# A change to a kernel

A Trainium2 kernel in Tile. Each change is traced through the code before it is run; then its result is given, and at the end why.

## The inputs

From the reference program:

~~~python
D_MODEL = 2048
BATCH = 1
SEQ = 256
DEPTH = 1
MIX_WIDTH = D_MODEL
GDN_HEADS = 8
GDN_HEAD_DIM = 128
GDN_WIDTH = GDN_HEADS * GDN_HEAD_DIM
GDN_CONV = 4
GDN_CHUNK = 64
MOBA_HEADS = 8
MOBA_HEAD_DIM = (MIX_WIDTH - GDN_WIDTH) // MOBA_HEADS
MOBA_WIDTH = MOBA_HEADS * MOBA_HEAD_DIM
MOBA_BLOCK = 256
MOBA_TOPK = 3
MOBA_Q_CHUNK = 32
ROPE_DIM = MOBA_HEAD_DIM // 4
ROPE_THETA = 500000.0
D_FF = 256 * ((8 * D_MODEL // 3 + 255) // 256)
N_MOD = 9
NORM_EPS = 1e-6
IN_COLS = 4 * GDN_WIDTH + 2 * GDN_HEADS + 3 * MOBA_WIDTH
kernel_name = "hymba_gdn_moba_macaron_adaln_block"
_drawn_inputs = setup_inputs
def setup_inputs(seed: int = 0) -> dict:
    key = jax.random.key(seed)
    ks = jax.random.split(key, 24)
    f32 = jnp.float32
    def dense(k, fan_in, shape, gain=1.0):
        return jax.random.normal(k, shape, f32) * (gain * fan_in ** -0.5)
    def gain_vec(k, n):
        return 1.0 + 0.1 * jax.random.normal(k, (DEPTH, n), f32)
    x = jax.random.normal(ks[0], (BATCH, SEQ, D_MODEL), f32)
    c = jax.random.normal(ks[1], (BATCH, D_MODEL), f32)
    w_ada = dense(ks[2], D_MODEL, (DEPTH, D_MODEL, N_MOD * D_MODEL), 0.5)
    b_ada = 0.02 * jax.random.normal(ks[3], (DEPTH, N_MOD * D_MODEL), f32)
    ffn1_pre_g = gain_vec(ks[4], D_MODEL)
    ffn1_post_g = gain_vec(ks[5], D_MODEL)
    ffn1_w_gate = dense(ks[6], D_MODEL, (DEPTH, D_MODEL, D_FF))
    ffn1_w_up = dense(ks[7], D_MODEL, (DEPTH, D_MODEL, D_FF))
    ffn1_w_down = dense(ks[8], D_FF, (DEPTH, D_FF, D_MODEL))
    mix_pre_g = gain_vec(ks[9], D_MODEL)
    mix_post_g = gain_vec(ks[10], D_MODEL)
    w_in = dense(ks[11], D_MODEL, (DEPTH, D_MODEL, IN_COLS))
    gdn_conv_w = dense(ks[12], GDN_CONV, (DEPTH, GDN_CONV, 3 * GDN_WIDTH))
    gdn_a_log = jnp.log(jax.random.uniform(ks[13], (DEPTH, GDN_HEADS), f32, 1.0, 16.0))
    dt = jnp.exp(jax.random.uniform(ks[14], (DEPTH, GDN_HEADS), f32, math.log(1e-3), math.log(1e-1)))
    gdn_dt_bias = dt + jnp.log(-jnp.expm1(-dt))
    gdn_norm_g = gain_vec(ks[15], GDN_HEAD_DIM)
    w_out = dense(ks[16], MIX_WIDTH, (DEPTH, MIX_WIDTH, D_MODEL))
    ffn2_pre_g = gain_vec(ks[17], D_MODEL)
    ffn2_post_g = gain_vec(ks[18], D_MODEL)
    ffn2_w_gate = dense(ks[19], D_MODEL, (DEPTH, D_MODEL, D_FF))
    ffn2_w_up = dense(ks[20], D_MODEL, (DEPTH, D_MODEL, D_FF))
    ffn2_w_down = dense(ks[21], D_FF, (DEPTH, D_FF, D_MODEL))
    return {"x": x, "c": c, "w_ada": w_ada, "b_ada": b_ada,
            "ffn1_pre_g": ffn1_pre_g, "ffn1_post_g": ffn1_post_g,
            "ffn1_w_gate": ffn1_w_gate, "ffn1_w_up": ffn1_w_up, "ffn1_w_down": ffn1_w_down,
            "mix_pre_g": mix_pre_g, "mix_post_g": mix_post_g, "w_in": w_in,
            "gdn_conv_w": gdn_conv_w, "gdn_a_log": gdn_a_log, "gdn_dt_bias": gdn_dt_bias,
            "gdn_norm_g": gdn_norm_g, "w_out": w_out,
            "ffn2_pre_g": ffn2_pre_g, "ffn2_post_g": ffn2_post_g,
            "ffn2_w_gate": ffn2_w_gate, "ffn2_w_up": ffn2_w_up, "ffn2_w_down": ffn2_w_down}
def setup_inputs(seed=0):
    import zlib
    import numpy as np
    out = dict(_drawn_inputs(seed))
    spreads = {}
    factors = {'ffn1_post_g': 3.39, 'ffn2_pre_g': 2.877, 'ffn2_post_g': 3.993}
    for name, (base, spread) in spreads.items():
        noise = np.random.default_rng([zlib.crc32(name.encode()), seed]).standard_normal(out[name].shape)
        drawn = base * np.exp(spread * noise) if base else spread * noise
        out[name] = jnp.asarray(drawn.astype(out[name].dtype))
    for name, factor in factors.items():
        out[name] = (out[name] * factor).astype(out[name].dtype)
    return out
~~~

## The kernel

This version passes the check below. Parts that the changes do not touch are left out, as marked.

~~~python
from contextlib import ExitStack, nullcontext
import numpy as np
import concourse.bass as bass
import concourse.bacc as bacc
import concourse.tile as tile
from concourse import bass_utils, mybir
# ... lines 7 to 12 stand in the diff
PSUM = bass.MemoryType.PSUM
P = 128
SEQ = 256
NT = SEQ // P
D = 2048
KC = D // P
NF = 5632 // 512
PARTS = (range(0, 4), range(4, 8), range(8, NF))
W2 = 2 * P
EPS = 1e-6
SCALE = 128.0 ** -0.5
NEG = -1e30
MAGIC1 = float(0x5F3759DF)
MAGIC = float(0x5F3759DF - (3 << 23) - (1 << 31))
LEAD = 14
STEPS = ((0, 2), (2, 5), (5, 8), (8, 12), (12, 16))
FIRST = 2
DRAIN, EARLY = 2, 1
FILL1, FILL2, FILL3 = 0.52, 0.78, 0.2
RB, WB = 4, 4
NB4, NB2 = 7, 12
WARM = 18
APART = 2
OFF = 48
LAG_G, LAG_ROWS, LAG_SUMS = 6, 2, 4
BANKS6 = ["acc"] * 4 + ["mix"] * 2
LEVELS = (2, 4, 8, 16, 32, 64)
C_Z, C_AB, C_MQ, C_MK, C_MV = 3072, 4096, 4112, 5136, 6160
def constants():
    i = np.arange(P)
    f = np.float32
    c = {}
    c["ident"] = np.eye(P)
    c["ones"] = np.ones((P, P))
    c["tri"] = (i[:, None] <= i[None, :])
    c["emask"] = np.where(i[:, None] <= i[None, :], 0.0, NEG)
    c["m1"] = ((i[None, :] % 2 == 1) & (i[:, None] == i[None, :] - 1))
    for s in LEVELS:
        c[f"m{s}"] = ((i[:, None] // s) % 2 == 1) & (i[None, :] // s == i[:, None] // s - 1)
    sm = np.where(i[None, :] <= i[:, None], 0.0, NEG)
    c["smask"] = np.concatenate([sm, np.zeros((P, P)), sm], axis=1)
    inv = 500000.0 ** (-np.arange(0, 32, 2, dtype=np.float32) / np.float32(32))
# ... lines 55 to 67 stand in the diff
        self.nc, self.tc, self.dr = nc, tc, dr
        self.jobs, self.credit = [], 0.0
        self.queues = ([], [], [])
        self.done = {}
    def step(self):
        for q in self.queues:
            while q:
                if next(q[0], True):
                    q.pop(0)
# ... lines 77 to 81 left out
    def split(self, src, hi, lo):
        self.nc.scalar.copy(hi, src)
        self.nc.vector.tensor_tensor(lo, src, hi.bitcast(F32), op=ALU.subtract)
    def wtile(self, src):
        rows, cols = src.shape
        n, h = rows // P, 1024 // cols
        out = []
        for k in range(0, n, h):
            m = min(h, n - k)
            t = self.rawp.tile([P, h, cols], F32, name="raw", tag="raw")[:, :m]
            self.nc.sync.dma_start(t, src[k * P:(k + m) * P].rearrange("(c p) n -> p c n", p=P))
            hi = self.wp.tile([P, h, cols], F32R, name="whi", tag="whi")[:, :m]
            lo = self.wp.tile([P, h, cols], F32R, name="wlo", tag="wlo")[:, :m]
            self.split(t, hi, lo)
            out.append((hi, lo))
# ... lines 97 to 103 left out
    def unit(self, acc, rows, src, col, stat, pair=False):
        rows = list(rows)
        groups = [[r] for r in rows[:-2]] + ([rows[-2:]] if pair else [[r] for r in rows[-2:]])
        for g in groups:
            ws = [self.wtile(src[r * 512:(r + 1) * 512, col:col + 512]) for r in g]
            for t in range(NT):
                s = slice(t * P, (t + 1) * P)
                for r, w in zip(g, ws):
                    for c in range(4):
                        hi, lo = stat(r * 4 + c)
                        self.mm = self.prod(acc[t], (hi[:, s], lo[:, s]), w(c), r == rows[0] and c == 0,
                                            r == rows[-1] and c == 3)
                self.step()
    def bank(self, kind, shape):
        b = self.banks[kind]
        b.append(b.pop(0))
        return self.psum.tile(shape, F32, name=kind, tag=b[-1], bufs=4 if b[-1] == "acc" else 2)
    def new_acc(self, tag=None):
        if tag:
            self.banks["acc"] = [tag] * 2
        return [self.bank("acc", [P, 512]) for _ in range(NT)]
    def h_at(self, k):
        return self.hT[k // 4][0][:, k % 4], self.hT[k // 4][1][:, k % 4]
    def fill(self):
        if self.jobs:
            self.credit += self.rate
            while self.credit >= 1 and self.jobs:
                self.credit -= 1
                self.jobs.pop(0)()
    def after(self, eng):
        done = self.done.pop(eng, None)
        return self.tc.issue_after(done.ins) if done else nullcontext()
# ... lines 136 to 224 stand in the diff
            for c in range(4):
                nc.tensor.matmul(ps[:, c], self.k("ones"), dg[:, c], start=True, stop=True)
            nc.scalar.copy(G, ps.rearrange("p c n -> p (c n)"))
# ... lines 228 to 233 stand in the diff
        v.tensor_scalar(out.bitcast(I32), t.bitcast(I32), 1, None, op0=ALU.logical_shift_right)
        v.tensor_scalar(out.bitcast(I32), out.bitcast(I32), -1.0, MAGIC, op0=ALU.mult, op1=ALU.add)
        for a2 in (64.0, 16.0, 4.0):
            v.scalar_tensor_tensor(u, out, a2, out, op0=ALU.mult, op1=ALU.mult)
            v.tensor_tensor(u, u, t, op=ALU.mult)
            last = v.scalar_tensor_tensor(out, u, 3.0, out, op0=ALU.subtract, op1=ALU.mult)
        return last
    def rsqrt1(self, out, t, tag):
        v = self.nc.vector
        u, tq = (self.sm.tile([P, 1], F32, name="rq_" + n, tag=tag + n) for n in "uq")
        v.tensor_scalar(out.bitcast(I32), t.bitcast(I32), 1, None, op0=ALU.logical_shift_right)
        v.tensor_scalar(out.bitcast(I32), out.bitcast(I32), -1.0, MAGIC1, op0=ALU.mult, op1=ALU.add)
        v.tensor_scalar(tq, t, -2.0 ** -13, None, op0=ALU.mult)
        for sc, c in ((t, 3.0), (t, 12.0), (tq, -3.0 / 32)):
            v.scalar_tensor_tensor(u, out, sc, out, op0=ALU.mult, op1=ALU.mult)
            last = v.scalar_tensor_tensor(out, u, c, out, op0=ALU.subtract, op1=ALU.mult)
        return last
    def rstd(self, parts, n, tag):
        s, r = (self.sm.tile([P, NT], F32, name=tag + m, tag=tag + m) for m in "sr")
        self.nc.vector.tensor_reduce(s, parts, axis=AX.X, op=ALU.add)
        self.nc.vector.tensor_scalar(s, s, 1.0 / n, EPS, op0=ALU.mult, op1=ALU.add)
# ... lines 255 to 260 left out
    def diag(self, dg, t, s, eng=None):
        if eng:
            return eng.activation(dg[:, t], self.k("ident"), AF.Copy, scale=s[:, t:t + 1])
        return self.nc.vector.tensor_scalar(dg[:, t], self.k("ident"), s[:, t:t + 1], None, op0=ALU.mult)
    def warm(self):
        h = self.hT[3][0]
        with self.tc.issue_after(self.mm.ins):
            ps = self.bank("ms", [P, 512])
            for n in range(WARM):
                self.nc.tensor.matmul(ps, h[:, 0, :P], h[:, 0:2], start=True, stop=True)
    def make_h(self, i, terms, ks, ts=range(NT)):
        nc = self.nc
        s = slice(ts[0] * P, (ts[-1] + 1) * P)
        for j in range(ks[0] // 2, ks[-1] // 2 + 1):
            kk = [k for k in ks if k // 2 == j]
            m = len(kk)
            full = self.tmp.tile([P, 2, SEQ], F32, name="hfull", **self.junk)
            ps = self.bank("ms", [P, 2, SEQ])
            for e, k in enumerate(kk):
                for t in ts:
                    out = ps[:, e, t * P:(t + 1) * P]
                    if len(terms[0]) == 1:
                        nc.tensor.transpose(out, terms[0][0](t, k), self.k("ident"))
                        continue
                    for n, (src, dg) in enumerate(terms):
                        nc.tensor.matmul(out, src(t, k), dg[:, t], start=n == 0, stop=n == len(terms) - 1)
            for e, k in enumerate(kk):
                act = nc.scalar.activation(full[:, e, s], ps[:, e, s], AF.Identity, bias=self.sh[i][:, k:k + 1],
                                           scale=self.d[i][:, k:k + 1])
            hi, lo = (a[:, kk[0] % 4:kk[0] % 4 + m, s] for a in self.hT[kk[0] // 4])
            nc.vector.tensor_copy(hi, full[:, :m, s])
            last = nc.vector.tensor_tensor(lo, full[:, :m, s], hi.bitcast(F32), op=ALU.subtract)
        return act, last
    def square_sum(self, src, acc):
        junk = self.tmp.tile([P, 512], F32, name="junk", **self.junk)
        self.nc.scalar.activation(junk, src, AF.Square, accum_out=acc)
    def stats(self):
        return self.sm.tile([P, 4, NT, 4], F32, name="stats", tag="stats")
# ... lines 299 to 303 left out
    def y_block(self, n, t, y, src, st, G, nxt):
# ... lines 305 to 309 left out
        v.tensor_tensor(y, src, G, op=ALU.mult)
        if nxt:
            junk = self.tmp.tile([P, 512], F32, name="junk", **self.junk)
            v.scalar_tensor_tensor(junk, y, 2.0, self.x[:, t, n * 512:(n + 1) * 512], op0=ALU.mult, op1=ALU.mult,
                                   accum_out=st[:, 1, t, n:n + 1])
            self.square_sum(y, st[:, 2, t, n:n + 1])
    def finish(self, i, ys, st, first=None):
# ... lines 317 to 321 left out
        def add(n, t):
            return v.scalar_tensor_tensor(x(n, t), ys[n][:, t], r[:, t:t + 1], x(n, t), op0=ALU.mult, op1=ALU.add)
        if first is None:
            r = self.sm.tile([P, NT], F32, name="ry", tag="ry")
            for t in range(NT):
# ... lines 327 to 331 left out
                for n in range(4):
                    if n == 3:
                        nc.gpsimd.tensor_tensor(ys[n][:, t], ys[n][:, t], self.G3, op=ALU.mult)
                    if t == 0 and n > 1:
                        u = self.tmp.tile([P, 512], F32, name="ry", tag="t4", bufs=2)
                        nc.scalar.activation(u, ys[n][:, t], AF.Copy, scale=rt)
                        nc.gpsimd.tensor_tensor(x(n, t), x(n, t), u, op=ALU.add)
                    else:
                        with self.tc.issue_after(self.tail.ins) if n == 1 and t == 0 else nullcontext():
                            add(n, t)
                    nc.sync.dma_start(self.dr["out"][t * P:(t + 1) * P, n * 512:(n + 1) * 512], x(n, t))
            return
        r, r2, rr = (self.sm.tile([P, NT], F32, name=m, tag=m) for m in ("fr", "fr2", "frr"))
        dg = self.tmp.tile([P, 2, NT, P], F32, name="dg", **self.junk)
        for t in range(NT):
            su, b = (self.sm.tile([P, 4], F32, name=m, tag=m) for m in ("su", "sb"))
            a = self.sm.tile([P, 1], F32, name="fa", tag="fa")
            rt = r[:, t:t + 1]
            v.tensor_reduce(su, st[:, :, t], axis=AX.X, op=ALU.add)
            v.tensor_scalar(a, su[:, 0:1], 1.0 / D, EPS, op0=ALU.mult, op1=ALU.add)
            self.rsqrt1(rt, a, "fu")
            v.tensor_scalar(b[:, 1:3], su[:, 1:3], 1.0 / D, None, op0=ALU.mult)
            v.tensor_scalar(b[:, 3:4], su[:, 3:4], 1.0 / D, EPS, op0=ALU.mult, op1=ALU.add)
            v.scalar_tensor_tensor(a, b[:, 2:3], rt, b[:, 1:2], op0=ALU.mult, op1=ALU.add)
            v.scalar_tensor_tensor(a, a, rt, b[:, 3:4], op0=ALU.mult, op1=ALU.add)
            v.tensor_scalar(a, a, EPS, None, op0=ALU.max)
            self.rsqrt1(r2[:, t:t + 1], a, "fu")
            done = v.tensor_tensor(rr[:, t:t + 1], rt, r2[:, t:t + 1], op=ALU.mult)
            self.diag(dg[:, 0], t, r2)
            act = self.diag(dg[:, 1], t, rr, nc.scalar)
        cut = lambda f: lambda t, k: f(t, k)[:, k % 4 * P:(k % 4 + 1) * P]
        xk = cut(lambda t, k: x(k // 4, t)), dg[:, 0]
        yk = cut(lambda t, k: ys[k // 4][:, t]), dg[:, 1]
# ... lines 365 to 368 left out
        src, col = first
        acc = self.new_acc("acc")
        ends, mms, w = {-1: (act, done)}, [], {}
        def held(*after):
            st = ExitStack()
            for i in after:
                st.enter_context(self.tc.issue_after(i.ins))
            return st
        def chunk(k, ts):
            n = k // 4
            if n and k % 4 == 0:
                with held(ends[k - 5][1]):
                    for t in range(NT):
                        add(n, t)
                        xs[t] = self.tmp.tile([P, 512], F32, name="xs", **self.gtag)
                        nc.scalar.activation(xs[t], x(n, t), AF.Copy, scale=r2[:, t:t + 1])
            with held(*mms[-1:]):
                ends[k] = self.make_h(i + 1, (xsk,) if n else (xk, yk), (k,), ts)
        def weights(p):
            with held(*ends[p * 2 - 1] if 0 < p < 4 else ()):
                w[p] = self.wtile(src[p * W2:(p + 1) * W2, col:col + 512])
        def products(k, ts):
            hi, lo = self.h_at(k)
            for t in ts:
                s = slice(t * P, (t + 1) * P)
                mm = self.prod(acc[t], (hi[:, s], lo[:, s]), w[k // 2](k % 2), k == 0, k == KC - 1)
            mms.append(mm)
        todo = [(k, (t,)) for t in range(NT) for k in range(APART)] + [(k, range(NT)) for k in range(APART, KC)]
        for m in range(len(todo) + 2):
            if m < len(todo):
                k, ts = todo[m]
                chunk(k, ts)
                if k % 2 == 0 and k // 2 not in w:
# ... lines 402 to 408 stand in the diff
        return acc
    def ffn(self, i, wg, wu, wd, start=None, first=None):
        nc = self.nc
        units = [(m, n) for n in range(NF) for m in "gu"]
        src = {"g": wg, "u": wu}
        gT = {}
        def product(u, acc, place=None):
            m, n = u
            if m == "g":
                gT[n] = sl = place or self.tmp.tile([P, NT, 512], F32, name="silu", tag="t4", bufs=2)
                for t in range(NT):
                    nc.scalar.activation(sl[:, t], acc[t], AF.Silu)
# ... lines 421 to 424 left out
        def turn(n):
            sl, pss = gT[n], []
            for j in range(2):
                ps = self.bank("ms", [P, 2, SEQ])
                for e in range(2):
                    for t in range(NT):
                        c = j * 2 + e
                        nc.tensor.transpose(ps[:, e, t * P:(t + 1) * P], sl[:, t, c * P:(c + 1) * P], self.k("ident"))
                pss.append(ps)
            hi = self.gp.tile([P, 4, SEQ], F32R, name="ghi", tag="ghi")
            lo = self.gp.tile([P, 4, SEQ], F32R, name="glo", tag="glo")
            for j, ps in enumerate(pss):
                jj = slice(j * 2, j * 2 + 2)
# ... lines 438 to 440 left out
        st = self.stats()
        lead = self.lead(units[:LEAD], src, start, product, turn) if start else ()
        for nth, blocks in enumerate(PARTS):
            for n in blocks:
# ... lines 445 to 448 left out
                for m in "gu":
                    acc, first = first or self.new_acc(), None
                    if (m, n) != units[0]:
                        self.unit(acc, range(4), src[m], n * 512, self.h_at)
# ... lines 453 to 457 left out
            if last and i < 2:
                self.queues[0].append(self.x_squares(st))
            for n in range(4):
                acc = self.new_acc()
                if last:
                    G = self.gate_rows(i, n)
                self.unit(acc, range(len(blocks)), wd[base * 512:], n * 512, stat, last and n == 3)
                if nth == 0:
                    ys[n] = self.tmp.tile([P, NT, 512], F32, name=f"y{n}", tag=f"y{n}")
                for t in range(NT):
# ... lines 468 to 471 left out
                    to = y if not last or i == n - 1 == 2 else self.tmp.tile([P, 512], F32, name="ysum", **self.junk)
                    self.tail = nc.vector.tensor_tensor(to, y, acc[t], op=ALU.add)
# ... lines 474 to 476 left out
    def lead(self, units, src, start, product, turn):
# ... lines 478 to 484 left out
        for nth, (k0, k1) in enumerate(STEPS):
# ... lines 486 to 491 left out
            for m, u in enumerate(units):
# ... lines 493 to 497 left out
                w = self.wtile(src[u[0]][k0 * P:k1 * P, u[1] * 512:(u[1] + 1) * 512])
                acc = kept.get(u) or self.new_acc("mix")
                first = u in part or k0 == 0
                for t in range(NT):
                    s = slice(t * P, (t + 1) * P)
                    for k in range(k0, k1):
                        hi, lo = self.h_at(k)
                        self.prod(acc[t], (hi[:, s], lo[:, s]), w(k - k0), first and k == k0,
                                  k == (k1 if u in part else KC) - 1)
                    if u in part:
                        pt = part[u][:, t]
                        if k0 == 0:
                            nc.scalar.copy(pt, acc[t])
                        else:
                            nc.vector.tensor_tensor(pt, pt, acc[t], op=ALU.add)
                if k1 == KC:
# ... lines 514 to 519 left out
    def tok_unit(self, col):
        acc = self.new_acc()
        self.unit(acc, range(4), self.dr["w_in"], col, self.h_at)
        return acc
    def conv_unit(self, which, half):
        nc = self.nc
        pre = self.tmp.tile([P, 4, SEQ], F32, name="qkv"[which] + "T", tag="b4", bufs=NB4)
        for c in range(4):
            col = which * 1024 + half * 512 + c * P
            w = self.wtile(self.dr["w_in"][:, col:col + P])
            ps = self.bank("acc", [P, SEQ])
            for k in range(KC):
                self.prod(ps, w(k), self.h_at(k), k == 0, k == KC - 1)
                if k % 8 == 7:
                    self.step()
            o = (which * 8 + half * 4 + c) * 4
            cw = lambda j: self.conv[:, o + j:o + j + 1]
            nc.scalar.activation(pre[:, c], ps, AF.Copy, scale=cw(3))
            for j in range(1, 4):
                nc.vector.scalar_tensor_tensor(pre[:, c, j:], ps[:, :SEQ - j], cw(3 - j), pre[:, c, j:],
                                               op0=ALU.mult, op1=ALU.add)
        nc.scalar.activation(pre, pre, AF.Silu)
        return pre
    def norm_sums(self, t, ss):
        nc = self.nc
        sq = self.tmp.tile([P, 4, SEQ], F32, name="sq", tag="b4", bufs=NB4)
        nc.scalar.activation(sq, t, AF.Square)
        for _ in range(LAG_SUMS):
            yield
        ps = self.bank("ms", [P, NT, 4])
        for u in range(NT):
            for c in range(4):
                nc.tensor.matmul(ps[:, u, c:c + 1], sq[:, c, u * P:(u + 1) * P], self.k("ones")[:, 0:1],
                                 start=True, stop=True)
        nc.vector.tensor_scalar(ss, ps, EPS, None, op0=ALU.add)
        yield
    def gates(self):
        nc = self.nc
        v = nc.vector
        one = lambda shp, n: self.yp.tile(shp, F32, name=n)
        S = [P, NT, 8]
# ... lines 561 to 567 stand in the diff
        yield
        ps = self.bank("ms", [P, SEQ])
        for k in range(KC):
            nc.tensor.matmul(ps[0:32], ab[:, k], self.h_at(k)[0], start=k == 0, stop=False, skip_group_check=True)
        for k in range(KC):
            nc.tensor.matmul(ps[0:16], ab[:, k, 0:16], self.h_at(k)[1], start=False, stop=k == KC - 1,
                             skip_group_check=True)
        r = self.tmp.tile([P, SEQ], F32, name="abT", tag="b2", bufs=NB2)[0:32]
        nc.scalar.copy(r, ps[0:32])
        yield
        ps = self.bank("ms", [P, NT, 32])
        for u in range(NT):
            nc.tensor.transpose(ps[:, u], r[:, u * P:(u + 1) * P], self.k("ident")[0:32, 0:32])
        ab2 = one([P, NT, 32], "ab2")
        nc.scalar.copy(ab2, ps)
        v.tensor_tensor(ab2[:, :, 0:16], ab2[:, :, 0:16], ab2[:, :, 16:32], op=ALU.add)
        ps = ab2
        yield
        v.tensor_tensor(t, ps[:, :, 0:8], adt[:, None, 8:16].to_broadcast(S), op=ALU.add)
        nc.scalar.activation(self.beta, ps[:, :, 8:16], AF.Exp, scale=-1.0)
        v.tensor_scalar(self.beta, self.beta, 1.0, None, op0=ALU.add)
# ... lines 589 to 591 left out
        last = nc.scalar.activation(e, e, AF.Exp, scale=-1.0)
        v.tensor_scalar(p, e, 2.0, None, op0=ALU.add)
# ... lines 594 to 597 left out
        for n in (13, 11, 9, 7, 5, 3):
            v.scalar_tensor_tensor(p, p, 1.0 / n, g, op0=ALU.add, op1=ALU.mult)
        v.scalar_tensor_tensor(e, p, 1.0, e, op0=ALU.add, op1=ALU.mult)
        v.tensor_scalar(t, t, 0.0, None, op0=ALU.max)
        v.scalar_tensor_tensor(t, e, 2.0, t, op0=ALU.mult, op1=ALU.add)
        with self.tc.issue_after(last.ins):
            nc.scalar.activation(adt[:, 0:8], adt[:, 0:8], AF.Exp)
        v.scalar_tensor_tensor(g, t, -1.0, adt[:, None, 0:8].to_broadcast(S), op0=ALU.mult, op1=ALU.mult)
        for _ in range(LAG_G):
            yield
        ps = self.bank("ms", S)
        for u in range(NT):
            nc.tensor.matmul(ps[:, u], self.k("tri"), g[:, u], start=True, stop=True)
        v.tensor_copy(G, ps)
        eG = one([P, 8], "eG")
        nc.scalar.activation(eG, G[:, 1], AF.Exp)
        self.g, self.G_, self.eG = g, G, eG
        yield
    def z_unit(self, half, z, acc=None):
        nc = self.nc
        acc = acc or self.tok_unit(C_Z + half * 512)
        for t in range(NT):
            nc.scalar.activation(z[:, t].rearrange("p h d -> p (h d)"), acc[t], AF.Silu)
            nc.vector.tensor_tensor(z[:, t], z[:, t], self.ng[:, None, :].to_broadcast([P, 4, P]), op=ALU.mult)
    def gdn(self, half, qT, kT, vT, ssq, ssk, o):
# ... lines 623 to 625 left out
        hs = slice(half * 4, half * 4 + 4)
        B4 = [P, 4, P]
        sm = lambda n, shp=(P, NT, 4): self.sm.tile(list(shp), F32, name=n, tag=n)
        b2 = lambda n: self.tmp.tile(B4, F32, name=n, tag="b2", bufs=NB2)
        ms = lambda: self.bank("ms", B4)
        bc = lambda a: a[:, :, None].to_broadcast(B4)
        ident = self.k("ident")
# ... lines 633 to 643 left out
        at = lambda t: lambda p: t[:, p]
        E, L, T, M, X = ([b2(n) for _ in range(NT)] for n in ("E", "L", "T", "M", "X"))
        for u in range(NT):
            gr = each(lambda p: self.g[:, u, half * 4 + p:half * 4 + p + 1].to_broadcast([P, P]),
# ... lines 648 to 650 left out
                v.scalar_tensor_tensor(E[u][:, p], gr[:, p], self.G_[:, u, h:h + 1], self.k("emask"),
                                       op0=ALU.subtract, op1=ALU.min)
# ... lines 653 to 671 left out
            v.tensor_tensor(T[u], T[u], self.kb("ident"), op=ALU.add)
# ... lines 673 to 695 left out
        ps = each(at(E[0]), at(w0))
# ... lines 697 to 738 left out
                nc.tensor.transpose(ps[:, p], o[:, u, p], self.k("ident"))
# ... lines 740 to 742 left out
    def rope_unit(self, col, name):
        nc = self.nc
        v = nc.vector
        acc = self.tok_unit(col)
        r = self.tmp.tile([P, NT, 4, P], F32, name=name + "r", tag="b4", bufs=NB4)
        for t in range(NT):
# ... lines 749 to 758 left out
            v.tensor_tensor(r[:, t, :, 16:32], u[:, 2], u[:, 3], op=ALU.add)
        return r
    def moba(self, half, raw, V):
# ... lines 762 to 764 left out
        hi, lo = self.yT[2 + half]
        part = (slice(0, P), slice(P, 3 * P))
        ident = self.k("ident")
        ms = lambda n: self.bank("ms", [P, n])
        b2 = lambda n: self.tmp.tile([P, 3 * P], F32, name=n, tag="b2", bufs=NB2)
        qk = []
        for r in raw:
            t = self.tmp.tile([P, 4, SEQ], F32, name="mt", tag="b4", bufs=NB4)
            for j in range(2):
                ps = self.bank("ms", [P, 2, SEQ])
                for e in range(2):
                    for u in range(NT):
                        nc.tensor.transpose(ps[:, e, u * P:(u + 1) * P], r[:, u, j * 2 + e], ident)
                nc.scalar.copy(t[:, j * 2:j * 2 + 2], ps)
            qk.append(t)
            yield
        kT, qT = qk
        st = [{} for _ in range(4)]
        def scores(p):
            ps = ms(3 * P)
# ... lines 785 to 787 left out
            v.tensor_tensor(s, ps, self.k("smask"), op=ALU.add)
            nb = st[p]["nb"] = self.sm.tile([P, 2], F32, name="nb", tag="nb")
            for t in range(NT):
                v.tensor_reduce(nb[:, t:t + 1], s[:, part[t]], axis=AX.X, op=ALU.max)
            v.tensor_scalar(nb, nb, -SCALE, None, op0=ALU.mult)
        def soft(p):
            s, nb = st[p]["s"], st[p]["nb"]
            den = self.sm.tile([P, 2], F32, name="den", tag="den")
            for t in range(NT):
                nc.scalar.activation(s[:, part[t]], s[:, part[t]], AF.Exp, bias=nb[:, t:t + 1], scale=SCALE,
                                     accum_out=den[:, t:t + 1])
# ... lines 799 to 801 left out
        def turn(p):
            s = st[p]["s"]
            ps = ms(3 * P)
            for b in range(3):
                nc.tensor.transpose(ps[:, b * P:(b + 1) * P], s[:, b * P:(b + 1) * P], ident)
            pt = st[p]["pt"] = b2("PT")
            nc.scalar.copy(pt, ps)
        def values(p):
            pt = st[p]["pt"]
            ps = ms(SEQ)
            mm(ps[:, 0:P], V[:, 0, p], pt[:, 0:P], start=True, stop=True)
            mm(ps[:, P:], V[:, 0, p], pt[:, P:2 * P], start=True, stop=False)
            mm(ps[:, P:], V[:, 1, p], pt[:, 2 * P:], start=False, stop=True)
            self.split(ps, hi[:, p], lo[:, p])
        stages = (scores, soft, turn, values)
        for n in range(4 + len(stages) - 1):
            for i, f in reversed(list(enumerate(stages))):
                if 0 <= n - i < 4:
                    f(n - i)
# ... lines 821 to 832 stand in the diff
        z0 = t4("z0")
        self.queues[0].append(self.gates())
        self.z_unit(0, z0, acc)
        qa, qb = self.queues[:2]
        for half in range(2):
            ssk, ssq = (self.sm.tile([P, NT, 4], F32, name="ss", tag="ss", bufs=4) for _ in range(2))
            kT = self.conv_unit(1, half)
            qb.append(self.norm_sums(kT, ssk))
            qT = self.conv_unit(0, half)
            qb.append(self.norm_sums(qT, ssq))
            vT = self.conv_unit(2, half)
            o = t4("o")
            qa.append(self.gdn(half, qT, kT, vT, ssq, ssk, o))
            if half == 0:
                qa.append(self.gdn_gate(0, o, z0))
        for half in range(2):
            kr = self.rope_unit(C_MK + half * 512, "k")
            qr = self.rope_unit(C_MQ + half * 512, "q")
            acc = self.tok_unit(C_MV + half * 512)
            V = t4("V")
            for t in range(NT):
                nc.scalar.copy(V[:, t].rearrange("p h d -> p (h d)"), acc[t])
            qb.append(self.moba(half, (kr, qr), V))
        z1 = t4("z1")
        self.z_unit(1, z1)
        qa.append(self.gdn_gate(1, o, z1))
        ys = []
        st = self.stats()
        qb.append(self.x_squares(st))
        stat = lambda k: (self.yT[k // 4][0][:, k % 4], self.yT[k // 4][1][:, k % 4])
        for n in range(4):
            acc = self.new_acc()
            G = self.gate_rows(1, n)
            self.unit(acc, (0, 2, 3, 1), self.dr["w_out"], n * 512, stat, n == 3)
            y = self.tmp.tile([P, NT, 512], F32, name=f"y{n}", tag="b4", bufs=NB4)
            ys.append(y)
            for t in range(NT):
                self.y_block(n, t, y[:, t], acc[t], st, G, True)
        return ys, st
    def pools(self, st, names):
        for n, (bufs, space) in names.items():
            kw = {"space": space} if space else {}
            setattr(self, n, st.enter_context(self.tc.tile_pool(name=n, bufs=bufs, reuse_waits="tile", **kw)))
    def run(self, stages=3):
        nc, tc, dr = self.nc, self.tc, self.dr
        with ExitStack() as st:
# ... lines 879 to 914 stand in the diff
                    self.jobs.pop(0)()
                for t in range(NT):
                    nc.sync.dma_start(self.x[:, t], dr["x"][t * P:(t + 1) * P])
                    for n in range(4):
                        self.square_sum(self.x[:, t, n * 512:(n + 1) * 512], xs[:, t, n:n + 1])
                    self.jobs.pop(0)()
                nc.sync.dma_start(self.cst, dr["const"][:, :W2])
                nc.sync.dma_start(self.bgt, dr["bg"])
                self.drain()
                r = self.rstd(xs, D, "rx")
                self.new_h()
                def h(k0, k1):
                    xs = self.tmp.tile([P, NT, 512], F32, name="xs", tag="t4", bufs=2)
                    for t in range(NT):
                        nc.scalar.activation(xs[:, t, :(k1 - k0) * P], self.x[:, t, k0 * P:k1 * P], AF.Copy,
                                             scale=r[:, t:t + 1])
                    self.make_h(0, ((lambda t, k: xs[:, t, (k - k0) * P:(k - k0 + 1) * P],),), range(k0, k1))
                start.h = h
                ys, st = self.ffn(0, dr["w1g"], dr["w1u"], dr["w1d"], start)
                acc = self.finish(0, ys, st, (dr["w_in"], C_Z) if stages > 1 else None)
                if stages == 1:
                    return
            with ExitStack() as s2:
                self.banks = {"acc": ["acc"], "ms": ["ms", "ms", "mix", "mix"]}
                self.pools(s2, {"yp": (1, None), "adap": (2, None), "tmp": (1, None)})
                self.junk = self.gtag = {"tag": "b2", "bufs": NB2}
                self.plan((5, 7, 6), FILL2)
                ys, st = self.mixer(acc)
                acc = self.finish(1, ys, st, (dr["w2g"], 0) if stages > 2 else None)
                if stages == 2:
                    return
            with ExitStack() as s3:
                self.banks = {"acc": BANKS6[:], "ms": ["ms"]}
                self.pools(s3, {"gp": (4, None), "adap": (3, None), "tmp": (1, None)})
# ... lines 949 to 963 stand in the diff
    a = np.ascontiguousarray
# ... lines 965 to 985 stand in the diff
    r = bass_utils.run_bass_kernel_spmd(nc, [ins], core_ids=[0])
    return r.results[0]["out"].reshape(1, SEQ, D)
~~~

## The check

Each version is built for the chip and then run in the instruction-level simulator with its race detector on. The run must end, and the outputs must be finite and agree with the reference within bounds. A version can fail by a data race, a semaphore race, a deadlock, NaN or inf, wrong values, a read of memory that it has not written, or a refusal by the build. The simulator fills memory that was never written with NaN and refuses most reads of bytes that still belong to an earlier tile. Tile gives a tile its slot at its first write; tiles of one tag take their slots in the order in which the code first writes them, while other ready work may be reordered; a deadlock over slots is found when the kernel is built.

## Change 1, to the kernel above

~~~diff
--- before.py
+++ after.py
@@ -7,6 +7,7 @@
 F32 = mybir.dt.float32
 F32R = mybir.dt.float32r
 I32 = mybir.dt.int32
+BF16 = mybir.dt.bfloat16
 AF = mybir.ActivationFunctionType
 ALU = mybir.AluOpType
 AX = mybir.AxisListType
@@ -55,13 +56,14 @@
     ang = np.arange(SEQ, dtype=np.float32)[:, None] * inv.astype(np.float32)[None, :]
     for n, v in (("cos", np.cos(ang)), ("sin", np.sin(ang))):
         c[n] = v.reshape(NT, P, 16).transpose(1, 0, 2).reshape(P, NT * 16)
-    off, cols, n = {}, [], 0
+    off, cols = {}, ([], [])
     for k, v in c.items():
-        off[k] = (n, v.shape[1])
-        n += v.shape[1]
-        cols.append(v.astype(f))
-    return np.ascontiguousarray(np.concatenate(cols, axis=1)), off
-CONST, COFF = constants()
+        m = k[0] == "m" or k in ("emask", "smask")
+        off[k] = (m, sum(w.shape[1] for w in cols[m]), v.shape[1])
+        cols[m].append(v.astype(f))
+    full, masks = (np.ascontiguousarray(np.concatenate(w, axis=1)) for w in cols)
+    return full, masks.astype(mybir.dt.np(BF16)), off
+CONST, MASKS, COFF = constants()
 NC = CONST.shape[1]
 class Layer:
     def __init__(self, nc, tc, dr):
@@ -136,89 +138,48 @@
     def drain(self):
         while self.jobs:
             self.jobs.pop(0)()
-    def ada_step(self, acc, srcs, k):
-        rows, cols = srcs[0].shape
-        n = rows // P
-        w = self.adap.tile([P, n, len(srcs), cols], F32, name="ada", tag="ada")
-        for v, src in enumerate(srcs):
-            self.nc.sync.dma_start(w[:, :, v], src.rearrange("(c p) n -> p c n", p=P))
-        for c in range(n):
-            s = self.sc[:, k + c:k + c + 1]
-            if k + c == 0:
-                with self.after("act"):
-                    self.nc.scalar.activation(acc, w[:, c], AF.Copy, scale=s)
-            else:
-                with self.after("dve"):
-                    self.nc.vector.scalar_tensor_tensor(acc, w[:, c], s, acc, op0=ALU.mult, op1=ALU.add)
-    def ada_jobs(self, v, done):
+    def ada_piece(self, acc, v, k, h):
+        w = self.adap.tile([P, D // 2], F32, name="ada", tag="ada")
+        r, cols = (v * KC + k) * P, slice(h * D // 2, (h + 1) * D // 2)
+        self.nc.sync.dma_start(w, self.dr["w_adaT"][r:r + P, cols])
+        with self.after("dve"):
+            self.nc.vector.scalar_tensor_tensor(w, w, 1.0, self.scb[:, cols], op0=ALU.mult, op1=ALU.mult,
+                                                accum_out=acc[:, h, k:k + 1])
+    def ada_jobs(self, v, ks, fin):
         st = {}
-        def job(half, k):
+        def job(k, h):
             def go():
-                if k == 0:
-                    st["acc"] = self.adap.tile([P, 1, 1024], F32, name="acc", tag="acc", bufs=1)
-                o = v * D + half * 1024
-                self.ada_step(st["acc"], [self.dr["w_ada"][k * P:(k + 1) * P, o:o + 1024]], k)
-                if k == KC - 1:
-                    done(range(half * 8, half * 8 + 8), st["acc"][:, 0])
+                if (k, h) == (ks[0], 0):
+                    st["acc"] = self.sm.tile([P, 2, KC], F32, name="am", tag="am", bufs=1)
+                self.ada_piece(st["acc"], v, k, h)
+                if (k, h) == (ks[-1], 1):
+                    fin(v, slice(ks[0], ks[-1] + 1), st["acc"])
             return go
-        return [job(h, k) for h in range(2) for k in range(KC)]
-    def col_sums(self, ps, acc, n):
-        for j in range(n):
-            self.nc.tensor.matmul(ps[:, j:j + 1], acc[:, j * P:(j + 1) * P], self.k("ones")[:, 0:1],
-                                  start=True, stop=True)
+        return [job(k, h) for k in ks for h in range(2)]
     def k(self, name):
-        o, n = COFF[name]
+        m, o, n = COFF[name]
+        if m:
+            return self.masks[:, o:o + n]
         return self.cst[:, o:o + n] if o < W2 else self.mcst[:, o - W2:o - W2 + n]
-    def fin_shift(self, i, js, acc):
-        n = len(js)
-        ps = self.bank("ms", [P, 512])
-        self.col_sums(ps, acc, n)
-        b0 = 3 * i * KC + js[0]
-        self.nc.vector.tensor_tensor(self.sh[i][:, js[0]:js[0] + n], ps[:, :n],
-                                     self.bgt[:, b0:b0 + n], op=ALU.add)
-    def fin_scale(self, i, js, acc):
-        n = len(js)
-        ps = self.bank("ms", [P, 512])
-        self.col_sums(ps, acc, n)
-        b0 = (3 * i + 1) * KC + js[0]
-        g0 = 9 * KC + i * KC + js[0]
-        d = self.d[i][:, js[0]:js[0] + n]
-        self.nc.vector.tensor_tensor(d, ps[:, :n], self.bgt[:, b0:b0 + n], op=ALU.add)
-        self.nc.vector.tensor_scalar(d, d, 1.0, None, op0=ALU.add)
-        self.nc.vector.tensor_tensor(d, d, self.bgt[:, g0:g0 + n], op=ALU.mult)
-    def fin_gate(self, i, js, acc):
-        n = len(js)
-        ps = self.bank("ms", [P, 512])
-        self.col_sums(ps, acc, n)
-        b0 = (3 * i + 2) * KC + js[0]
-        g0 = 12 * KC + js[0]
-        d = self.gc[:, js[0]:js[0] + n]
-        self.nc.vector.tensor_tensor(d, ps[:, :n], self.bgt[:, b0:b0 + n], op=ALU.add)
-        self.nc.vector.tensor_tensor(d, d, self.bgt[:, g0:g0 + n], op=ALU.mult)
-    def fin_gate_rows(self, i, js, acc):
-        v = self.nc.vector
-        g = self.wide[1].tile([P, 1024], F32, name="gate", **self.wide[0])
-        self.gate[js[0] // 8] = g
-        for n in range(2):
-            c = slice(n * 512, n * 512 + 512)
-            o = js[0] * P + n * 512
-            b, pg = (self.tmp.tile([P, 512], F32, name="G", **self.gtag) for _ in range(2))
-            for t, r in ((b, 2 * i), (pg, 2 * i + 1)):
-                self.nc.sync.dma_start(t, self.dr["gr"][r:r + 1, o:o + 512].broadcast_to([P, 512]))
-            ps = self.bank("ms", [P, 512])
-            self.nc.tensor.matmul(ps, self.k("ones"), acc[:, c], start=True, stop=True)
-            v.tensor_tensor(g[:, c], ps, b, op=ALU.add)
-            v.scalar_tensor_tensor(g[:, c], g[:, c], 0.5, pg, op0=ALU.mult, op1=ALU.mult)
+    def fin(self, v, ks, acc):
+        i, m = v // 3, v % 3
+        out = (self.sh, self.d, self.gc)[m][i][:, ks]
+        at = lambda n: self.bgt[:, n * KC + ks.start:n * KC + ks.stop]
+        w = self.nc.vector
+        w.tensor_tensor(out, acc[:, 0, ks], acc[:, 1, ks], op=ALU.add)
+        w.tensor_tensor(out, out, at(v), op=ALU.add)
+        if m == 1:
+            w.scalar_tensor_tensor(out, out, 1.0, at(9 + i), op0=ALU.add, op1=ALU.mult)
+        if m == 2:
+            w.scalar_tensor_tensor(out, out, 1.0 if i == 1 else 0.5, at(12 + i), op0=ALU.mult, op1=ALU.mult)
     def gate_rows(self, i, n):
-        if i != 1:
-            return self.gate[n // 2][:, n % 2 * 512:n % 2 * 512 + 512]
         nc = self.nc
         G = self.tmp.tile([P, 512], F32, name="G", **self.gtag)
         def stages():
             dg = self.tmp.tile([P, 4, P], F32, name="dg", **self.junk)
             for c in range(4):
                 k = n * 4 + c
-                nc.vector.tensor_scalar(dg[:, c], self.k("ident"), self.gc[:, k:k + 1], None, op0=ALU.mult)
+                nc.vector.tensor_scalar(dg[:, c], self.k("ident"), self.gc[i][:, k:k + 1], None, op0=ALU.mult)
             for _ in range(LAG_ROWS):
                 yield
             ps = self.bank("ms", [P, 4, P])
@@ -228,6 +189,18 @@
             yield
         self.queues[2].append(stages())
         return G
+    def spread_c(self):
+        nc = self.nc
+        one = self.tmp.tile([1, P], F32, name="one", **self.junk)
+        nc.vector.memset(one, 1.0)
+        for h in range(2):
+            row = self.tmp.tile([1, D // 2], F32, name="row", tag="t4", bufs=2)
+            nc.sync.dma_start(row, self.dr["c"][:, h * D // 2:(h + 1) * D // 2])
+            for n in range(2):
+                ps = self.bank("acc", [P, 512])
+                nc.tensor.matmul(ps, one, row[:, n * 512:(n + 1) * 512], start=True, stop=True)
+                o = h * D // 2 + n * 512
+                nc.scalar.activation(self.scb[:, o:o + 512], ps, AF.Silu)
     def rsqrt(self, out, t, tag):
         v = self.nc.vector
         u = self.sm.tile(list(t.shape), F32, name="rq_u", tag=tag)
@@ -402,7 +375,7 @@
                     weights(k // 2)
             if m > 1:
                 products(*todo[m - 2])
-        self.done["act"], dve = ends[KC - 1]
+        dve = ends[KC - 1][1]
         with self.tc.issue_after(dve.ins):
             for t in range(NT):
                 self.done["dve"] = add(0, t)
@@ -561,7 +534,7 @@
         self.beta, g, G, t, e, p = (one(S, n) for n in ("beta", "g", "G", "gt", "ge", "gp_"))
         w = self.tmp.tile([P, KC, 16], F32, name="wab", tag="b2", bufs=NB2)
         nc.gpsimd.dma_start(w, self.dr["w_ab"].rearrange("p (k n) -> p k n", n=16))
-        adt = one([P, 16], "adt")
+        adt = self.adt
         nc.gpsimd.dma_start(adt, self.dr["adt"].broadcast_to([P, 16]))
         ab = self.tmp.tile([P, KC, 32], F32R, name="ab", tag="b2", bufs=NB2)
         self.split(w, ab[:, :, 0:16], ab[:, :, 16:32])
@@ -821,12 +794,14 @@
             yield
     def mixer(self, acc):
         nc = self.nc
-        self.yp.tile([P, OFF], F32, name="off")
+        self.conv = self.yp.tile([P, 96], F32, name="convw")
+        nc.gpsimd.dma_start(self.conv, self.dr["conv"])
+        self.adt = self.yp.tile([P, 16], F32, name="adt")
         self.yT = [[self.yp.tile([P, 4, SEQ], F32R, name=f"yt{p}{g}") for p in "hl"] for g in range(4)]
+        self.masks = self.yp.tile([P, MASKS.shape[1]], BF16, name="masks")
+        nc.gpsimd.dma_start(self.masks, self.dr["masks"])
         self.mcst = self.yp.tile([P, NC - W2], F32, name="mcst")
         nc.gpsimd.dma_start(self.mcst, self.dr["const"][:, W2:])
-        self.conv = self.yp.tile([P, 96], F32, name="convw")
-        nc.gpsimd.dma_start(self.conv, self.dr["conv"])
         self.ng = self.yp.tile([P, P], F32, name="ng")
         nc.gpsimd.dma_start(self.ng, self.dr["ng"].broadcast_to([P, P]))
         t4 = lambda n: self.tmp.tile([P, NT, 4, P], F32, name=n, tag="b4", bufs=NB4)
@@ -879,36 +854,20 @@
             self.pools(st, {"cp": (1, None), "rawp": (RB, None), "wp": (WB, None),
                             "hp": (1, None), "sm": (2, None), "psum": (1, PSUM)})
             self.banks = {"acc": BANKS6[:], "ms": ["ms"]}
-            self.sc = self.cp.tile([P, KC], F32, name="sc")
-            nc.sync.dma_start(self.sc, dr["cT"])
-            self.bgt = self.cp.tile([P, 13 * KC], F32, name="bgt")
+            self.bgt = self.cp.tile([P, 15 * KC], F32, name="bgt")
             self.cst = self.cp.tile([P, W2], F32, name="cst")
             self.x = self.cp.tile([P, NT, D], F32, name="x")
-            nc.scalar.activation(self.sc, self.sc, AF.Silu)
-            self.d = [self.cp.tile([P, KC], F32, name=f"d{i}") for i in range(3)]
-            self.gc = self.cp.tile([P, KC], F32, name="gc")
-            self.gate = [None] * 2
-            self.sh = [self.cp.tile([P, KC], F32, name=f"sh{i}") for i in range(3)]
+            self.scb = self.cp.tile([P, D], F32, name="scb")
+            self.sh, self.d, self.gc = ([self.cp.tile([P, KC], F32, name=f"{n}{i}") for i in range(3)]
+                                        for n in ("sh", "d", "gc"))
             with ExitStack() as s1:
                 self.pools(s1, {"gp": (4, None), "adap": (3, None), "tmp": (1, None)})
                 self.gp.tile([P, OFF], F32, name="off", bufs=1)
                 self.junk = {"tag": "junk", "bufs": 3}
                 self.gtag = {"tag": "G", "bufs": 2}
-                self.wide = {"tag": "acc5", "bufs": 2}, self.adap
                 def start(k0, k1):
-                    n = (k1 - k0) * P
-                    m = max(1, 512 // n)
-                    fin = self.fin_shift, self.fin_scale
-                    acc = self.adap.tile([P, 2, 512], F32, name="acc5", tag="acc5", bufs=2)[:, :, :n]
-                    def job(r):
-                        def go():
-                            self.ada_step(acc, [dr["w_ada"][r * P:(r + m) * P, v * D + k0 * P:v * D + k1 * P]
-                                                for v in range(2)], r)
-                            if r + m == KC:
-                                for v in (1, 0):
-                                    fin[v](0, range(k0, k1), acc[:, v])
-                        return go
-                    self.jobs = [job(r) for r in range(0, KC, m)]
+                    self.jobs = [f for v in (1, 0) for f in self.ada_jobs(v, range(k0, k1), self.fin)]
+                self.spread_c()
                 start(*STEPS[0])
                 xs = self.sm.tile([P, NT, 4], F32, name="xs", tag="xs")
                 for n in range(FIRST):
@@ -949,15 +908,13 @@
                 self.gp.tile([P, OFF], F32, name="off", bufs=1)
                 self.junk = {"tag": "junk", "bufs": 3}
                 self.gtag = {"tag": "G", "bufs": 2}
-                self.wide = {"tag": "wide", "bufs": 2}, self.tmp
                 self.plan((8,), FILL3)
                 ys, st = self.ffn(2, dr["w2g"], dr["w2u"], dr["w2d"], first=acc)
                 self.finish(2, ys, st)
     def plan(self, vs, rate):
         self.jobs, self.rate, self.credit = [], rate, 0.0
         for v in vs:
-            f = (self.fin_shift, self.fin_scale, self.fin_gate if v == 5 else self.fin_gate_rows)[v % 3]
-            self.jobs += self.ada_jobs(v, lambda js, a, f=f, i=v // 3: f(i, js, a))
+            self.jobs += self.ada_jobs(v, range(KC), self.fin)
 def kernel(x, c, w_ada, b_ada, ffn1_pre_g, ffn1_post_g, ffn1_w_gate, ffn1_w_up, ffn1_w_down,
            mix_pre_g, mix_post_g, w_in, gdn_conv_w, gdn_a_log, gdn_dt_bias, gdn_norm_g, w_out,
            ffn2_pre_g, ffn2_post_g, ffn2_w_gate, ffn2_w_up, ffn2_w_down, stages=3):
@@ -965,21 +922,20 @@
     n = np.asarray
     cols = lambda v: n(v).reshape(-1, P).T
     ins = {
-        "x": a(n(x)[0]), "cT": a(cols(c)), "w_ada": a(n(w_ada)[0]),
+        "x": a(n(x)[0]), "c": a(n(c)), "w_adaT": a(n(w_ada)[0].T),
         "bg": a(np.concatenate([cols(b_ada), cols(ffn1_pre_g), cols(mix_pre_g), cols(ffn2_pre_g),
-                                cols(mix_post_g)], axis=1)),
-        "gr": a(np.stack([r for i, g in enumerate((ffn1_post_g, mix_post_g, ffn2_post_g))
-                          for r in (n(b_ada)[0, (3 * i + 2) * D:(3 * i + 3) * D], n(g)[0])])),
+                                cols(ffn1_post_g), cols(mix_post_g), cols(ffn2_post_g)], axis=1)),
         "w1g": a(n(ffn1_w_gate)[0]), "w1u": a(n(ffn1_w_up)[0]), "w1d": a(n(ffn1_w_down)[0]),
         "w2g": a(n(ffn2_w_gate)[0]), "w2u": a(n(ffn2_w_up)[0]), "w2d": a(n(ffn2_w_down)[0]),
         "w_in": a(n(w_in)[0]), "w_out": a(n(w_out)[0]),
         "w_ab": a(n(w_in)[0][:, C_AB:C_MQ].reshape(KC, P, 16).transpose(1, 0, 2).reshape(P, KC * 16)),
         "conv": a(n(gdn_conv_w)[0].reshape(4, 24, P).transpose(2, 1, 0).reshape(P, 96)),
         "adt": a(np.concatenate([n(gdn_a_log), n(gdn_dt_bias)], axis=1)),
-        "ng": a(n(gdn_norm_g)), "const": CONST,
+        "ng": a(n(gdn_norm_g)), "const": CONST, "masks": MASKS,
     }
     nc = bacc.Bacc("TRN2", target_bir_lowering=False, num_devices=1)
-    dr = {k: nc.dram_tensor(k, v.shape, F32, kind="ExternalInput").ap() for k, v in ins.items()}
+    dr = {k: nc.dram_tensor(k, v.shape, BF16 if k == "masks" else F32, kind="ExternalInput").ap()
+          for k, v in ins.items()}
     dr["out"] = nc.dram_tensor("out", (SEQ, D), F32, kind="ExternalOutput").ap()
     with tile.TileContext(nc) as tc:
         Layer(nc, tc, dr).run(stages)
~~~

### Trace

1. Hunks in order.
 - `BF16` is added.
 - `constants()` splits its columns into `CONST` (fp32) and `MASKS` (bf16); `COFF` entries become `(m, o, n)`.
 - `ada_step`, `col_sums` and four `fin_*` helpers go. `ada_piece`, a new `ada_jobs` and one `fin` come in. They touch tag "ada" ([P, 1024] fp32), tag "am" in `sm` (bufs=1), `scb`, `bgt`, `sh`, `d` and `gc`.
 - `gate_rows` builds every gate from `gc[i]` through diag and matmul.
 - `spread_c` is new: tags junk and t4, "acc" banks, writes `scb`.
 - `finish` drops `done["act"]`.
 - `gates` takes `self.adt`.
 - `mixer` reorders its `yp` tiles and loads `masks`.
 - `run` has a 15*KC `bgt`, `scb`, lists for `sh`/`d`/`gc`, and a new `start`.
 - `plan` and the host arrays follow.

2. Masks. `m = k[0] == "m" or k in ("emask", "smask")` picks m1, m2 to m64, emask and smask. The offset sums the widths already in `cols[m]`, before the append, so it is right. ident and ones stay first in `CONST`: offsets 0 and 128, both below W2 = 256, so `k` returns them from `cst`. tri, cos and sin start at 256 and fall in `mcst`. The mask values are 0, 1 and -1e30, and rounding -1e30 to bf16 is harmless. `masks` is loaded in `mixer` from a BF16 DRAM tensor into a BF16 tile, so the DMA does not cast. The Vector engine computes in fp32 internally, and the printed uses of emask and smask are Vector operands. Closed.

3. `spread_c`. `one` is [1, 128], written by `memset` before use. `row` is [1, 1024], written by a DMA from `dr["c"]`, shape [1, 2048]. `matmul(ps, one, row[...512])` contracts over K = 1 and leaves c in all 128 partitions of one 512-column fp32 bank. The Silu writes `scb` at o = 0, 512, 1024 and 1536, so all 2048 columns are covered. It is called before `start(*STEPS[0])`, so every `ada_piece` follows in program order. Closed.

4. `ada_piece` arithmetic. Row r = (v*16 + k)*128 of `w_adaT` is output column v*2048 + k*128, and partition p adds p. The product with `scb[:, cols]` is summed into `acc[:, h, k:k+1]`, half h covering 1024 inputs. `fin` adds the two halves. The result has layout [p, k], which is what `sh`, `d` and `gc` use. All operands are fp32 in SBUF starting at partition 0. Correct value.

5. `fin` constants. `bg` is b_ada (blocks 0-8), three pre gains (9-11), three post gains (12-14): 15 blocks, matching 15*KC. Scale: (out + 1) * block 9+i. Gate: out * 0.5 * block 12+i for i = 0 and 2, and 1.0 for i = 1, as the old rows and `fin_gate` gave. Closed.

6. `gate_rows` reads `gc[i]`, whose only write is the `fin` at the end of all 32 jobs; formerly half 0 finished after 16. Is `gc[2]` ready at n = 0 of the last part? Stage 3 has 21 units of 8 steps = 168, plus two earlier down passes of 4*4*2 = 32 each = 64, so 232 steps. If each step fills once, 232*0.2 = 46 jobs, above 32. The `fill` call itself is in left-out lines, so this is only a consistency count.

7. The start-up sequence of `run`. Who writes `bgt` before the first `fin`? Its only printed load is `nc.sync.dma_start(self.bgt, dr["bg"])`, which stands after the `x` loads:
 - `start(*STEPS[0])` with STEPS[0] = (0, 2);
 - `for n in range(FIRST): self.jobs.pop(0)()`, FIRST = 2, two jobs;
 - `for t in range(NT)`: the `x` load, four `square_sum`, `self.jobs.pop(0)()`, two more jobs;
 - then `cst`, then `bgt`, then `self.drain()`.
 Four jobs are therefore traced before the DMA into `bgt`.

8. The old job list here: n = 256, m = 512 // 256 = 2, so r = 0, 2, ..., 14, eight jobs. The finish ran only at `r + m == KC`, which is the eighth. Four popped jobs (r = 0, 2, 4, 6) never reached it; it ran in `drain`, after the load. The early pops were safe for that reason.

9. The new list: `[f for v in (1, 0) for f in self.ada_jobs(v, range(0, 2), self.fin)]`. For v = 1 it yields (k, h) = (0,0), (0,1), (1,0), (1,1), then the same four for v = 0: eight jobs again, but in two groups of four.
 - Job 1: (0,0) equals (ks[0], 0), takes the "am" tile, writes acc[:, 0, 0].
 - Job 2: (0,1) writes acc[:, 1, 0].
 - Job 3, in the t = 0 trip: (1,0) writes acc[:, 0, 1].
 - Job 4, in the t = 1 trip: (1,1) equals (ks[-1], 1), so it calls `fin(1, slice(0, 2), acc)`.
 Thus the fourth popped job finishes v = 1.

10. That `fin` has i = 0, m = 1. It runs `w.tensor_tensor(out, out, at(v), op=ALU.add)` with at(1) = bgt[:, 16:18], then reads at(9) = bgt[:, 144:146]. Does an earlier write of `bgt` exist? The run hunk shows only `self.bgt = self.cp.tile([P, 15 * KC], F32, name="bgt")` before it, and every line from there to the fourth pop is printed; none writes it. The later DMA cannot serve: dependencies follow the traced order, so the DMA is a write after this read. The tile has no write at all when it is read, so the bytes are unwritten.

11. Could reordering of ready work put the DMA first? The read precedes the write on the same bytes, so the tracker holds the write back. The fault holds on every schedule. Had the simulator let it pass, `d[0][:, 0:2]` would be NaN, and `make_h` would carry it on as a scale.

12. Remaining places. `acc` in "am" with bufs=1 is reused only after `fin` has read it, and jobs run in order, so there is no slot cycle; only the written columns are read, because `ks` is absolute. `done["act"]` has no remaining `after("act")` in the printed code. `self.adt` is written by the DMA in `gates` before its reads. `self.conv` is loaded at the top of `mixer`. `mcst` is NC - W2 wide, with NC now counting `CONST` alone. No second failure found.

13. Weighing: the certain fault is the read of `bgt` by the fourth start-up job, ahead of its only load. NaN could only follow as its consequence. A refusal for other reasons has no support in the printed operands. The forecast is a read of never-written memory, met at `fin` for v = 1 before the `bgt` DMA.

Verdict before the run: it reads memory that it has not written, or goes out of bounds (chance of passing: 3 in 100).

### Result

The version read memory that it had not written, or went out of bounds.

~~~text
RuntimeError: Attempt to read data for sbuf tensor bgt_73 (id: 6) accessed memory that's uninitialized
~~~

## Trying a fix

Steps 7 to 10 found this fault: `bgt_73` is the `bgt` tile, read by `fin` for v = 1 in the fourth popped job. The repair must load `bgt` before any pop, so its DMA moves up; keeping the half-by-half job order leaves the change intact.

~~~diff
--- before.py
+++ after.py
@@ -869,4 +869,5 @@
                     self.jobs = [f for v in (1, 0) for f in self.ada_jobs(v, range(k0, k1), self.fin)]
                 self.spread_c()
+                nc.sync.dma_start(self.bgt, dr["bg"])
                 start(*STEPS[0])
                 xs = self.sm.tile([P, NT, 4], F32, name="xs", tag="xs")
@@ -879,5 +880,4 @@
                     self.jobs.pop(0)()
                 nc.sync.dma_start(self.cst, dr["const"][:, :W2])
-                nc.sync.dma_start(self.bgt, dr["bg"])
                 self.drain()
                 r = self.rstd(xs, D, "rx")
~~~

The DMA fills all 240 columns of `bgt` before the first `fin` is traced, so Tile makes the reads wait for it. No tile, slot or byte is added. `fin` needs no `cst`, whose load still precedes its first use in `make_h`. The refused read comes from a run, so the build with its slot search has likely passed. What remains is a fault the early stop hid, such as the bf16 masks in left-out lines of `gdn` or wrong values later. Chance of passing: 82 in 100.

The patched version passed the check.

The run confirms that loading `bgt` early removes the refused read, and that nothing it hid fails the check; the patched version was not run on a chip. The patch cures the fault and keeps the change. "must load `bgt` before any pop" asks too much: any place before the fourth pop serves. What it gives up is that the `bgt` load no longer queues behind the `x` and `cst` loads.

## Why change 1 failed

The deciding rule, that a tile's bytes must be written before they are read, comes from the check's description and the message. Before the change the finish ran only at `r + m == KC`, the eighth job, inside `drain()`, so the late load was early enough.

A chip would be harmed too (not run): by the code, `d[0][:, 0:2]` would be computed from whatever `bgt` held before its load, and `make_h` uses it as a scale.

The trace in hindsight. Steps 7 to 10 decided it. Recounted, the two jobs from `FIRST`, two from `NT`, and the column ranges 16:18 and 144:146 all hold. Step 6's 168 and 64 steps follow from the printed loops, but it rests on a left-out `fill` call and says so. The failing run agrees with step 11: the load did not come before the read. It stopped before any output was compared, so it does not test the values of steps 2 to 6; that it reached a run means that the build found no deadlock over slots, as step 12 says of "am". The patched version keeps those parts of the change and passes, which agrees with them as far as the check reaches but tests none of them alone.

To carry over. When a change regroups a job list so that a finishing step comes earlier, count the jobs popped before each load in the start-up code, and check that every tile the finishing step reads has been loaded by then.
